# A change to a kernel

A Trainium2 kernel in raw Bass. Each change is traced through the code before it is run; then its result is given, and at the end why.

## The inputs

From the reference program:

~~~python
D_MODEL = 1024
BATCH = 1
SEQ = 512
DEPTH = 1
CHUNK = 64
N_META = 16
SB_HEADS = 4
SB_HEAD_DIM = 64
SB_WIDTH = SB_HEADS * SB_HEAD_DIM
SSM_WIDTH = D_MODEL // 2
SSM_GROUP = 16
SSM_GROUPS = SSM_WIDTH // SSM_GROUP
SSM_STATE = 64
FFN_DIM = ((8 * D_MODEL // 3 + 127) // 128) * 128
CONV_WIDTH = 3
Q_BLOCK = 128
N_BRANCH = 2
IN_WIDTH = 3 * SB_WIDTH + SSM_WIDTH + N_BRANCH * D_MODEL
RMS_EPS = 1e-6
DT_MIN = 1e-3
DT_MAX = 1e-1
A_RE_MAX = -1e-4
kernel_name = "hybrid_stickbreak_s5_convffn"
_drawn_inputs = setup_inputs
def setup_inputs(seed: int = 0) -> dict:
    key = jax.random.key(seed)
    ks = jax.random.split(key, 24)
    f32 = jnp.float32
    nrm = lambda k, shape, s: (jax.random.normal(k, shape, f32) * s).astype(f32)
    n_idx = jnp.arange(SSM_STATE, dtype=f32)
    log_step = jax.random.uniform(ks[8], (DEPTH, SSM_GROUPS), f32,
                                  math.log(DT_MIN), math.log(DT_MAX))
    return {
        "x": nrm(ks[0], (BATCH, SEQ, D_MODEL), 1.0),
        "meta_tokens": nrm(ks[1], (N_META, D_MODEL), 1.0),
        "norm1_g": 1.0 + nrm(ks[2], (DEPTH, D_MODEL), 0.01),
        "w_in": nrm(ks[3], (DEPTH, D_MODEL, IN_WIDTH), D_MODEL ** -0.5),
        "q_norm_g": 1.0 + nrm(ks[4], (DEPTH, SB_HEAD_DIM), 0.01),
        "k_norm_g": 1.0 + nrm(ks[5], (DEPTH, SB_HEAD_DIM), 0.01),
        "ssm_a_re": -0.5 * (1.0 + nrm(ks[6], (DEPTH, SSM_GROUPS, SSM_STATE), 0.01)),
        "ssm_a_im": math.pi * n_idx + nrm(ks[7], (DEPTH, SSM_GROUPS, SSM_STATE), 0.01),
        "ssm_log_step": log_step,
        "ssm_b_re": nrm(ks[9], (DEPTH, SSM_GROUPS, SSM_STATE, SSM_GROUP), (2 * SSM_GROUP) ** -0.5),
        "ssm_b_im": nrm(ks[10], (DEPTH, SSM_GROUPS, SSM_STATE, SSM_GROUP), (2 * SSM_GROUP) ** -0.5),
        "ssm_c_re": nrm(ks[11], (DEPTH, SSM_GROUPS, SSM_GROUP, SSM_STATE), (2 * SSM_STATE) ** -0.5),
        "ssm_c_im": nrm(ks[12], (DEPTH, SSM_GROUPS, SSM_GROUP, SSM_STATE), (2 * SSM_STATE) ** -0.5),
        "ssm_d": nrm(ks[13], (DEPTH, SSM_GROUPS, SSM_GROUP), 1.0),
        "w_glu": nrm(ks[14], (DEPTH, SSM_WIDTH, SSM_WIDTH), SSM_WIDTH ** -0.5),
        "b_glu": nrm(ks[15], (DEPTH, SSM_WIDTH), 0.01),
        "w_attn_proj": nrm(ks[16], (DEPTH, SB_WIDTH, D_MODEL), SB_WIDTH ** -0.5),
        "w_ssm_proj": nrm(ks[17], (DEPTH, SSM_WIDTH, D_MODEL), SSM_WIDTH ** -0.5),
        "w_o": nrm(ks[18], (DEPTH, D_MODEL, D_MODEL), D_MODEL ** -0.5),
        "norm2_g": 1.0 + nrm(ks[19], (DEPTH, D_MODEL), 0.01),
        "w_up": nrm(ks[20], (DEPTH, D_MODEL, 2 * FFN_DIM), D_MODEL ** -0.5),
        "conv_w": nrm(ks[21], (DEPTH, CONV_WIDTH, 2 * FFN_DIM), CONV_WIDTH ** -0.5),
        "conv_b": nrm(ks[22], (DEPTH, 2 * FFN_DIM), 0.01),
        "w_down": nrm(ks[23], (DEPTH, FFN_DIM, D_MODEL), FFN_DIM ** -0.5),
    }
def setup_inputs(seed=0):
    import zlib
    import numpy as np
    out = dict(_drawn_inputs(seed))
    spreads = {}
    factors = {'norm1_g': 8.0,
     'q_norm_g': 8.0,
     'k_norm_g': 8.0,
     'ssm_a_re': 64.0,
     'ssm_a_im': 40.408,
     'ssm_log_step': 40.328,
     'ssm_b_re': 57.776,
     'ssm_b_im': 57.92,
     'ssm_c_re': 57.32,
     'ssm_c_im': 57.576,
     'b_glu': 58.151,
     'norm2_g': 31.598,
     'conv_b': 32.596}
    for name, (base, spread) in spreads.items():
        noise = np.random.default_rng([zlib.crc32(name.encode()), seed]).standard_normal(out[name].shape)
        drawn = base * np.exp(spread * noise) if base else spread * noise
        out[name] = __import__('jax').numpy.asarray(drawn.astype(out[name].dtype))
    for name, factor in factors.items():
        out[name] = (out[name] * factor).astype(out[name].dtype)
    return out
~~~

## The kernel

This version passes the check below. Parts that the changes do not touch are left out, as marked.

~~~python
from contextlib import ExitStack
import concourse.bass as bass
from concourse import mybir
F32 = mybir.dt.float32
F32R = mybir.dt.float32r
BF16 = mybir.dt.bfloat16
ALU = mybir.AluOpType
ACT = mybir.ActivationFunctionType
P = 128
D = 1024
SEQ = 512
META = 16
L = META + SEQ
LATE0 = 12
LL = L - LATE0
# ... lines 16 to 20 left out
GROUPS, GH, ST = 32, 16, 64
KS = SW // P
PAIRS = GROUPS // 2
# ... lines 24 to 28 left out
T8 = 8
NC = L // T8
RP = PAIRS // 4
ROUNDS = 4
# ... lines 33 to 45 left out
(S_STEP, S_MAG, S_SIN, S_SINH, S_COS, S_TH, S_LST, S_LRE, S_N, S_FR, S_FI, S_D2, S_D4, S_DEN, S_NR,
 S_T1, S_T2) = range(17)
U_SSM, U_K, U_V, U_Q, U_GATE, U_GLU, U_PROJ, U_WO, U_UP, U_DOWN, U_END = \
# ... lines 49 to 56 left out
HALVES = (slice(0, BANK_OFF[2]), slice(BANK_OFF[2], ATT_COLS))
# ... lines 58 to 68 left out
MOVES = {2: [("u_write", 0)], 3: [("u_write", 1)], 4: [("u_write", 2), ("u_read", 0)],
         5: [("u_write", 3), ("u_read", 1), ("toep", 0)], 10: [("y_write", 0), ("toep", 1)],
         11: [("u_read", 2)], 13: [("y_write", 1), ("toep", 2)], 14: [("u_read", 3)],
         16: [("y_write", 2), ("toep", 3)], 19: [("y_write", 3)], 20: [("y_read", 0)]}
ROW_ARE, ROW_AIM, ROW_STEP, ROW_SKIP = 0, 32, 64, 96
# ... lines 74 to 80 left out
def bank_cols(b):
    return slice(BANK_OFF[b], BANK_OFF[b] + BANK_COLS[b])
def shared_queries(region, other):
    return max(region[3], other[3]), min(region[4], other[4])
def hybrid_trunk(nc, x, meta_tokens, norm1_g, w_in, q_norm_g, k_norm_g, ssm_a_re, ssm_a_im,
                 ssm_log_step, ssm_b_re, ssm_b_im, ssm_c_re, ssm_c_im, ssm_d, w_glu, b_glu,
                 w_attn_proj, w_ssm_proj, w_o, norm2_g, w_up, conv_w, conv_b, w_down, out):
    u_dram = nc.dram_tensor("u_dram", (SW, T8, NC), F32, kind="Internal").ap()
    y_dram = nc.dram_tensor("y_dram", (SW, T8, NC), F32, kind="Internal").ap()
    ctx = ExitStack()
    with ctx:
        def alloc(stack, name, shape, dt=F32):
            return stack.enter_context(nc.sbuf_tensor(name, shape, dt))
        def sb(name, shape, dt=F32):
            return alloc(ctx, name, shape, dt)
        def sem(name):
            return ctx.enter_context(nc.semaphore(name))
        ps = ctx.enter_context(nc.psum_tensor("ps", [P, 8, 512], F32))
# ... lines 99 to 104 left out
        ident = sb("ident", [P, P])
# ... lines 106 to 110 left out
        stack = alloc(start, "stack", [P, 3, P])
# ... lines 112 to 115 left out
        gates = alloc(mix, "gates", [P, 16 * LL])
        ta, tb, sq0, sq1 = (gates[:, 16 * LL - (i + 1) * L:16 * LL - i * L] for i in range(4))
        sq = [sq0, sq1]
        hout_end = 16 * LL - 4 * L
        HOUT = 2 * RP * (T8 + 1) * GH
        vT = [gates[:, i * L:(i + 1) * L] for i in range(2)]
        gate = [gates[:, i * LL:(i + 1) * LL] for i in range(16)]
# ... lines 123 to 137 left out
        mask = alloc(mix, "mask", [P, P], BF16)
        mask_last = alloc(mix, "mask_last", [P, META], BF16)
        g1 = alloc(mix, "g1", [P, KD])
        early = ExitStack()
        turning = ExitStack()
        uy = alloc(turning, "uy", [P, 2, T8, NC])
        turning.close()
        mod = alloc(early, "mod", [P, 4, RP, NC])
        uc = alloc(early, "uc", [P, 2, 2 * RP, NC])
        given = ExitStack()
        braw = alloc(given, "braw", [P, 2, PAIRS, GH])
        given.close()
        yg = alloc(early, "yg", [P, 2 * RP, NC])
        rot = alloc(early, "rot", [P, 2, PAIRS, NC])
# ... lines 152 to 170 stand in the diff
        early.close()
        scr = ExitStack()
        under = ExitStack()
        yT = alloc(under, "yT", [P, KS, T8, NC])
        gh = alloc(under, "gh", [P, KS, L], F32R)
        gl = alloc(under, "gl", [P, KS, L], F32R)
        aw = alloc(under, "aw", [P, ATT_COLS])
        awh = alloc(under, "awh", [P, ATT_COLS], F32R)
        under.close()
        mh = alloc(scr, "mh", [P, KD, LL], F32R)
        ml = alloc(scr, "ml", [P, KD, LL], F32R)
        pad2 = alloc(scr, "pad2", [P, 3 * KS * L + 2 * ATT_COLS - 2 * KD * LL + 16])
        heads = ExitStack()
        awl = alloc(heads, "awl", [P, ATT_COLS], F32R)
# ... lines 185 to 210 left out
        unit_done = sem("unit_done")
        drained = sem("drained")
        par_in = sem("par_in")
        stk_in = sem("stk_in")
# ... lines 215 to 232 left out
        rb_set = sem("rb_set")
        small_a = sem("small_a")
        small_v = sem("small_v")
        ct_set = sem("ct_set")
        pw_set = sem("pw_set")
        b_set = sem("b_set")
# ... lines 239 to 245 left out
        kern_out = [sem(f"kern_out{i}") for i in range(ROUNDS)]
        u_out = [sem(f"u_out{i}") for i in range(ROUNDS)]
        u_in = [sem(f"u_in{i}") for i in range(ROUNDS)]
        y_out = [sem(f"y_out{i}") for i in range(ROUNDS)]
# ... lines 250 to 279 left out
        gate_raw = sem("gate_raw")
# ... lines 281 to 315 left out
        def psum2(bank, width, part=slice(0, P)):
# ... lines 317 to 319 left out
        def linker(eng, link):
            count = [0]
            def wait_for(ins):
                count[0] += 1
                ins.then_inc(link, 1)
                eng.wait_ge(link, count[0])
            return wait_for
        def both(ap):
            return ap[:, 0], ap[:, 1]
        def cmul(eng, link, o, a, b, t):
            link(eng.tensor_tensor(o[0], a[0], b[0], ALU.mult))
            link(eng.tensor_tensor(t, a[1], b[1], ALU.mult))
            link(eng.tensor_tensor(o[0], o[0], t, ALU.subtract))
            link(eng.tensor_tensor(o[1], a[0], b[1], ALU.mult))
            link(eng.tensor_tensor(t, a[1], b[0], ALU.mult))
            link(eng.tensor_tensor(o[1], o[1], t, ALU.add))
        def extend_turns(eng, link, j, t):
            n = 1 << j
            w = min(n, NC - n)
            shape = [P, PAIRS, w]
            cmul(eng, link, [rot[:, c, :, n:n + w] for c in range(2)],
# ... lines 341 to 357 stand in the diff
            def in_cols(c0):
                return w_in[0].rearrange("(k p) c -> p k c", p=P)[:, :, c0:c0 + P]
            def load(slot, parts):
                at = 0
                for src in parts:
                    n = src.shape[1] * src.shape[2]
                    sp.dma_start(raw[slot][:, at:at + n].rearrange("p (k c) -> p k c", c=src.shape[2]),
                                 src).then_inc(raw_in[slot], 16)
                    at += n
            def halved(src):
                k = src.shape[1]
                return [src[:, 0:(k + 1) // 2, :], src[:, (k + 1) // 2:k, :]]
            def source(unit):
# ... lines 371 to 395 left out
            sp.dma_start(xtok[META:TT_ROWS, 0, :], x[0, 0:TT_ROWS - META, :]).then_inc(x_in[0], 16)
            sp.dma_start(xtok[0:META, 0, :], meta_tokens).then_inc(x_in[0], 16)
            rest = x[0, TT_ROWS - META:SEQ, :].rearrange("(i p) d -> p i d", p=TT_ROWS)
            for i in range(2):
                sp.dma_start(xtok[0:TT_ROWS, 1 + i, :], rest[:, i, :]).then_inc(x_in[1], 16)
            sp.dma_start(xtok[0:TT_ROWS, 3:NTT, :], rest[:, 2:NTT - 1, :]).then_inc(x_in[2], 16)
            load(0, source(0))
            load(1, source(1))
            for c, (b_in, c_in) in enumerate(((ssm_b_re, ssm_c_re), (ssm_b_im, ssm_c_im))):
                sp.dma_start(braw[:, c], b_in[0].rearrange("(r g) p h -> (g p) r h", g=2))\
                    .then_inc(bc_in, 16)
                for d in range(2):
                    sp.dma_start(cdup[:, c, :, d, :],
                                 c_in[0].rearrange("(t g) h p -> (g h) t p", g=8)).then_inc(bc_in, 16)
            rows = [(stack[:, 1, :], conv_w[0].rearrange("j (m c) -> (j m) c", c=P)[0:P, :]),
                    (stack[0:4, 2, :], conv_w[0].rearrange("j (m c) -> (j m) c", c=P)[P:P + 4, :]),
                    (stack[4:48, 2, :], conv_b[0].rearrange("(m c) -> m c", c=P)),
                    (stack[48:56, 2, :], norm2_g[0].rearrange("(m c) -> m c", c=P)),
                    (stack[56:60, 2, :], b_glu[0].rearrange("(m c) -> m c", c=P)),
                    (stack[60:61, 2, 0:DH], q_norm_g), (stack[60:61, 2, DH:P], q_norm_g),
                    (stack[61:62, 2, 0:DH], k_norm_g), (stack[61:62, 2, DH:P], k_norm_g)]
            for dst, src in rows:
                sp.dma_start(dst, src).then_inc(par_in, 16)
            def u_write(r):
                sp.wait_ge(drained, r + 1)
                sp.dma_start(u_dram[r * P:(r + 1) * P], uy[:, r % 2]).then_inc(u_out[r], 16)
            def u_read(r):
                sp.wait_ge(u_out[r], 16)
                if r >= 2:
                    sp.wait_ge(y_ps, r - 1)
                src = u_dram[r * P:(r + 1) * P].rearrange("(g h) j c -> j h g c", h=GH)
                for j in range(T8):
# ... lines 428 to 434 stand in the diff
                for j in range(T8):
                    sp.dma_start(dst[j], yg[GH * j:GH * (j + 1)]).then_inc(y_out[r], 16)
            def y_read(_):
                for r in range(ROUNDS):
                    sp.wait_ge(y_out[r], 16 * T8)
                sp.wait_ge(st_set, ROUNDS)
                sp.wait_ge(y_ps, ROUNDS)
                sp.dma_start(yT[:], y_dram.rearrange("(r p) j c -> p r j c", p=P)).then_inc(y_in, 16)
            move = {"u_write": u_write, "u_read": u_read, "toep": toep_move, "y_write": y_write,
                    "y_read": y_read}
            for done in range(U_UP - 2):
                sp.wait_ge(lo_ready, done + 1)
                load((done + 2) % 2, source(done + 2))
                for name, r in MOVES.get(done, []):
                    move[name](r)
            with sp.Fori(0, KF) as f:
                for part in range(2):
                    sp.wait_ge(lo_ready, f * 2 + (U_UP - 1 + part))
                    load(part, up_source(f, part))
            def store(m, s):
                sp.wait_ge(yt_set, m + 1)
                dst = out[0].rearrange("(t p) c -> p t c", p=P)[:, :, bass.ds(m * P, P)]
                sp.dma_start(dst, yt[s][:]).then_inc(out_done[s], 16)
            def down_load(m):
                for half in range(2):
                    sp.wait_ge(lo_ready, m * 2 + (U_DOWN - 1 + half))
# ... lines 461 to 463 left out
            with sp.Fori(1, KD // 2) as mm:
# ... lines 465 to 469 left out
            for s in range(2):
                sp.wait_ge(out_done[s], 16 * KD // 2)
        @block.gpsimd
        def _(pool):
            link = linker(pool, pool_link)
            pool.memset(stack[:, 0, :], 0.0).then_inc(stack_zero, 1)
            link(pool.memset(ident[:], 0.0))
            link(pool.affine_select(out=ident[:], in_=ident[:], compare_op=ALU.not_equal, fill=1.0,
# ... lines 478 to 483 left out
            link(pool.memset(bpair[:], 0.0))
# ... lines 485 to 489 left out
            link(pool.memset(toep[:], 0.0))
# ... lines 491 to 508 left out
            def square(o, a):
                o, a = en[:, o], en[:, a]
                t = tmp(3, PAIRS)
# ... lines 512 to 515 left out
            pool.wait_ge(small_v, 3)
            pool.tensor_copy(en[:, 1, 0], sm[:, S_COS, :])
            link(pool.tensor_copy(en[:, 1, 1], sm[:, S_SIN, :]))
# ... lines 519 to 521 left out
            def input_map(r):
                if r:
                    pool.wait_ge(g_t, r)
                pr = slice(r * RP, (r + 1) * RP)
                shape = [P, RP, T8, GH]
                cmul(pool, link, both(g_in),
                     [pw[:, c, 0:T8, pr].rearrange("p n r -> p r n").unsqueeze(3)
                      .broadcast_to(shape) for c in range(2)],
                     [bb[:, c, pr, :].unsqueeze(2).broadcast_to(shape) for c in range(2)],
                     tmp(RP, T8, GH))
                pool.nop().then_inc(g_ready, 1)
            def output_map(r):
                if r >= 2:
                    pool.wait_ge(y_ps, r - 1)
                pr = slice(r * RP, (r + 1) * RP)
                shape = [P, RP, T8 + 1, GH]
                a = [pw[:, c, :, pr].rearrange("p n r -> p r n").unsqueeze(3).broadcast_to(shape)
                     for c in range(2)]
                b = [ct[:, c, pr, :].unsqueeze(2).broadcast_to(shape) for c in range(2)]
                t = tmp(RP, T8 + 1, GH)
                o = both(hout[r % 2])
                link(pool.tensor_tensor(o[0], a[0], b[0], ALU.mult))
                link(pool.tensor_tensor(t, a[1], b[1], ALU.mult))
                link(pool.tensor_tensor(o[0], o[0], t, ALU.add))
                link(pool.tensor_tensor(o[1], a[0], b[1], ALU.mult))
# ... lines 547 to 563 stand in the diff
            link(pool.memset(tri, -1.0))
            link(pool.tensor_copy(negones[:], tri))
            link(pool.affine_select(out=tri, in_=tri, compare_op=ALU.is_ge, fill=0.0,
                                    base=0, pattern=[[-1, P]], channel_multiplier=1))
            link(pool.tensor_copy(negtri[:], tri))
            link(pool.tensor_copy(ident_bf[:], ident[:]))
            link(pool.memset(mask[:], NEG))
            link(pool.affine_select(out=mask[:], in_=mask[:], compare_op=ALU.is_ge, fill=0.0,
                                    base=0, pattern=[[-1, P]], channel_multiplier=1))
            first = Q_LAST - KEY0[4]
            link(pool.memset(mask_last[:], 0.0))
            link(pool.affine_select(out=mask_last[:], in_=mask_last[:], compare_op=ALU.is_ge,
                                    fill=NEG, base=-first, pattern=[[0, META]],
                                    channel_multiplier=1))
# ... lines 578 to 581 left out
            for unit in range(U_PROJ):
                for name, i in STEPS.get(unit, []):
                    if name == "prep" and 1 <= i < ROUNDS - 1:
                        input_map(i + 1)
                        output_map(i + 1)
                    if name == "readout" and i + 1 == ROUNDS:
                        pool.wait_ge(y_ps, ROUNDS)
                        pool.wait_ge(yg_set, ROUNDS)
                        for part, i in ((slice(DH, P), 0), (slice(0, DH), 1)):
# ... lines 591 to 593 left out
            for m in range(KD):
                pool.wait_ge(m_gated, m + 1)
                pool.tensor_tensor(ma[m % 2][:], ma[m % 2][:], mb[m % 2][:], ALU.add)\
                    .then_inc(m_sum, 1)
            for m in range(KD):
# ... lines 599 to 601 left out
                else:
                    pool.wait_ge(h_acc, m)
                    pool.tensor_tensor(acc[:], acc[:], sqh[m % 2][:], ALU.add).then_inc(h_acc, 1)
# ... lines 605 to 612 left out
        @block.scalar
        def _(act):
            link = linker(act, act_link)
            def split(unit, slot, n):
                act.wait_ge(raw_in[slot], (unit - slot) * 16 + 32)
                if not isinstance(unit, int) or unit >= 2:
                    act.wait_ge(unit_done, unit - 1)
                act.activation(hi[slot][:, 0:n * P], raw[slot][:, 0:n * P], ACT.Copy)\
                    .then_inc(hi_ready, 1)
            act.dma_start(gain[:], norm1_g[0].rearrange("(m c) -> m c", c=P)).then_inc(gain_in, 16)
            act.dma_start(lst[ROW_STEP:ROW_STEP + PAIRS, :],
                          ssm_log_step[0].rearrange("(r g) -> r g", g=2)).then_inc(stk_in, 16)
            act.wait_ge(stack_zero, 1)
            act.dma_start(stack[ROW_ARE:ROW_ARE + PAIRS, 0, :],
# ... lines 627 to 642 stand in the diff
            for k in range(KD):
                act.wait_ge(xt_ps, k + 1)
                act.activation(halves(hT[:, k], HL), psum2(4 + 2 * (k % 2), HL), ACT.Copy)\
                    .then_inc(xt_copied, 1)
                act.activation(halves(xh[:, k], HL), psum2(4 + 2 * (k % 2), HL), ACT.Copy,
# ... lines 648 to 653 stand in the diff
                link(act.activation(rb[:], kT[:, 0], ACT.Ln))
                act.activation(rb[:], rb[:], ACT.Exp, scale=-0.5).then_inc(rb_a, 1)
            def norm(i):
                is_k, t, _ = norm_of(i)
                w = L if is_k else LL
                act.wait_ge(ss_v, i + 1)
                link(act.activation(ta[:, 0:w], tb[:, 0:w], ACT.Ln))
                act.activation(ta[:, 0:w], ta[:, 0:w], ACT.Exp, scale=-0.5).then_inc(rs_a, 1)
            def prep(r):
                act.wait_ge(g_t, r + 1)
# ... lines 664 to 671 stand in the diff
                act.activation(vh[:, 0:4, c0:c0 + P],
                               ps[:, 4, :].rearrange("p (k c) -> p k c", c=P), ACT.Copy)
                act.activation(vh[:, 4, c0:c0 + P], ps[:, 5, 0:P], ACT.Copy).then_inc(vh_set, 1)
            def readout(r):
                act.preload_act_table_set("gelu_apprx_tanh_and_others")
                act.wait_ge(y_ps, r + 1)
                if r:
                    act.wait_ge(y_out[r - 1], 16 * T8)
# ... lines 680 to 687 stand in the diff
                    head_q(0)
                    head_q(1)
            def head_k(t):
                act.wait_ge(normed, 4)
                if t:
                    act.wait_ge(z_ps, 2 * t)
                act.activation(kh[:], kT[:, t], ACT.Copy).then_inc(kh_set, 1)
            def head_q(h):
                if h >= 2:
                    act.wait_ge(z_ps, h - 1)
                part = slice(DH * (h % 2), DH * (h % 2) + DH)
                act.activation(qzh[h % 2][part, :], qT[part, h // 2, 0:LL], ACT.Copy)\
                    .then_inc(qh_set, 1)
            def scores(h):
# ... lines 702 to 707 left out
                for cols_ in HALVES:
                    ins = act.activation(aw[:, cols_], aw[:, cols_], ACT.Exp, scale=-1.0)
# ... lines 710 to 717 left out
            def suffix(h):
# ... lines 719 to 724 left out
                for b in range(4):
                    ins = act.activation(aw[:, bank_cols(b)], ps[:, 4 + b, 0:BANK_COLS[b]], ACT.Exp)
# ... lines 727 to 729 left out
            def values(h):
                act.wait_ge(av_ps, h + 1)
                part = slice(DH * (h % 2), DH * (h % 2) + DH)
# ... lines 733 to 736 left out
            def gelu(i):
                if i == 0:
                    act.wait_ge(y_in, 16)
                for r in (2 * i, 2 * i + 1):
                    act.activation(gh[:, r].rearrange("p (c j) -> p c j", j=T8),
# ... lines 742 to 746 left out
            def evacuate(unit):
                if U_K <= unit < U_V or U_Q <= unit < U_GATE:
                    i = unit - U_K if unit < U_V else unit - U_Q + 2
                    is_k, t, _ = norm_of(i)
                    dst, w = (kT, L) if is_k else (qT, LL)
# ... lines 752 to 754 left out
                    act.activation(sq[i % 2][:, 0:w], dst[:, t, 0:w], ACT.Square)\
# ... lines 756 to 795 left out
            for m in range(KD):
# ... lines 797 to 802 left out
                act.activation(xh[:, m, 0:LL], hT[:, m, LATE0:L], ACT.Copy,
                               scale=cols[:, COL_N2 + m:COL_N2 + m + 1]).then_inc(zh_set, 1)
# ... lines 805 to 807 left out
            act.activation(rb[:, 0:LL], rb[:, 0:LL], ACT.Exp, scale=-0.5).then_inc(r2_a, 1)
# ... lines 809 to 813 left out
            def up(f, s, tiles=KD):
                for part in range(2):
# ... lines 816 to 820 left out
                    act.activation(cv[s][:, part], ut[s][:, part, 2:2 + SEQ], ACT.Identity,
                                   bias=cols[:, bass.ds(m + COL_CB, 1)],
                                   scale=cols[:, bass.ds(m + COL_CW, 1)]).then_inc(cv_a, 1)
# ... lines 824 to 856 left out
        def _(dve):
# ... lines 858 to 863 left out
            def newton(r, v, t, factor=1.0):
                link(dve.tensor_tensor(t, r, r, ALU.mult))
                link(dve.tensor_tensor(t, t, v, ALU.mult))
                link(dve.tensor_scalar(t, t, -0.5 * factor, 1.5 * factor, ALU.mult, ALU.add))
                return dve.tensor_tensor(r, r, t, ALU.mult)
            dve.wait_ge(stk_in, 16 * STK_DMAS)
            sr = slice(ROW_STEP, ROW_STEP + PAIRS)
            dve.tensor_copy(stack[sr, 0, :].rearrange("r (g p) -> r g p", g=2),
                            lst[sr].unsqueeze(2).broadcast_to([PAIRS, 2, ST]))\
# ... lines 873 to 875 left out
            link(dve.tensor_copy(colc[:], ps[:, 0, 0:P]))
# ... lines 877 to 881 left out
            def add_square(k):
# ... lines 883 to 885 left out
                else:
                    dve.wait_ge(x_acc, k)
                    dve.tensor_tensor(qT[:, 0], qT[:, 0], kT[:, k % 2], ALU.add)\
                       .then_inc(x_acc, 1)
            def s(i):
                return sm[:, i, :]
            def tt(o, a, b, op):
                link(dve.tensor_tensor(s(o), s(a), s(b), op))
            are = colc[:, ROW_ARE:ROW_ARE + PAIRS]
            aim = colc[:, ROW_AIM:ROW_AIM + PAIRS]
            dve.tensor_scalar(s(S_LRE), are, A_RE_MAX, None, ALU.min).then_inc(small_v, 1)
            dve.wait_ge(small_v, 1)
            dve.wait_ge(small_a, 1)
            link(dve.tensor_tensor(s(S_LST), s(S_LRE), s(S_STEP), ALU.mult))
            link(dve.tensor_tensor(s(S_TH), aim, s(S_STEP), ALU.mult))
            link(dve.tensor_scalar(s(S_N), s(S_TH), 1.0 / TWO_PI, ROUND_MAGIC, ALU.mult, ALU.add))
            link(dve.tensor_scalar(s(S_N), s(S_N), ROUND_MAGIC, None, ALU.subtract))
            for c in (CW1, CW2, CW3):
                link(dve.scalar_tensor_tensor(s(S_TH), s(S_N), -c, s(S_TH), ALU.mult, ALU.add))
            dve.tensor_scalar(s(S_TH), s(S_TH), PI_BELOW, -PI_BELOW, ALU.min, ALU.max)\
               .then_inc(small_v, 1)
            split(0, 0, KD)
            dve.wait_ge(g1_set, 1)
            for k in range(KD):
                x_lo(k)
                if k:
                    add_square(k - 1)
                if k == 4:
                    split(1, 1, KD)
            add_square(KD - 1)
            tt(S_T1, S_LRE, S_LRE, ALU.mult)
# ... lines 917 to 928 stand in the diff
            dve.wait_ge(masks_set, 2)
            link(dve.tensor_tensor(pw[:, 0, 1, :], s(S_MAG), s(S_COS), ALU.mult))
            link(dve.tensor_tensor(pw[:, 1, 1, :], s(S_MAG), s(S_SIN), ALU.mult))
            link(dve.tensor_scalar(s(S_NR), pw[:, 0, 1, :], 1.0, None, ALU.subtract))
            tt(S_T1, S_NR, S_LRE, ALU.mult)
            link(dve.tensor_tensor(s(S_T2), pw[:, 1, 1, :], aim, ALU.mult))
            tt(S_FR, S_T1, S_T2, ALU.add)
            link(dve.tensor_tensor(s(S_T1), pw[:, 1, 1, :], s(S_LRE), ALU.mult))
            link(dve.tensor_tensor(s(S_T2), s(S_NR), aim, ALU.mult))
            tt(S_FI, S_T1, S_T2, ALU.subtract)
            tt(S_FR, S_FR, S_DEN, ALU.mult)
            link(dve.tensor_tensor(s(S_FI), s(S_FI), s(S_DEN), ALU.mult))
            tt(S_D2, S_MAG, S_MAG, ALU.mult)
            tt(S_D4, S_D2, S_D2, ALU.mult)
            dve.tensor_tensor(s(S_D2), s(S_D4), s(S_D4), ALU.mult).then_inc(small_v, 1)
            dve.wait_ge(small_v, 3)
            def powers(_):
                for n in (1, 2, 4):
                    at = [pw[:, c, n:n + 1, :].broadcast_to([P, n, PAIRS]) for c in range(2)]
                    t = uc[:, 1].rearrange("p g c -> p (g c)")[:, 0:n * PAIRS]
                    cmul(dve, link, [pw[:, c, n + 1:2 * n + 1, :] for c in range(2)],
                         [pw[:, c, 1:n + 1, :] for c in range(2)], at,
                         t.rearrange("p (n r) -> p n r", r=PAIRS))
                dve.nop().then_inc(pw_set, 1)
            def b_factor(_):
                dve.wait_ge(bc_in, 16 * BC_DMAS)
                f = [sm[:, c, :].unsqueeze(2).broadcast_to([P, PAIRS, GH]) for c in (S_FR, S_FI)]
                t = uc[:, 1].rearrange("p g c -> p (g c)")[:, 0:PAIRS * GH]
# ... lines 957 to 963 stand in the diff
            def turns(_):
                dve.wait_ge(rot_set, 1)
                t = yg[:].rearrange("p g c -> p (g c)")
                for j in (4, 5, 6):
                    extend_turns(dve, link, j, t)
                link(dve.tensor_copy(decay[:, :, 1:NC], sm[:, S_D2, :].unsqueeze(2)
                                     .broadcast_to([P, PAIRS, NC - 1])))
            def spread(_):
                dve.wait_ge(rb_ps, 1)
                dve.tensor_scalar(halves(kT[:, 0], HL), psum2(6, HL), 1.0 / D, EPS, ALU.mult,
                                  ALU.add).then_inc(rb_v, 1)
                dve.wait_ge(rb_a, 1)
                newton(rb[:], kT[:, 0], kT[:, 1]).then_inc(rb_set, 1)
                dve.wait_ge(rb_set, 1)
            def columns(i):
# ... lines 979 to 983 left out
                for c in range(2):
                    src = ps[:, 4 + c, :].rearrange("p (r g h) -> p r g h", g=2, h=GH)
                    for g in range(2):
                        part = slice(ST * g, ST * g + ST)
                        ins = dve.tensor_scalar(ct[part, c], src[part, :, g, :], 1.0 - 2.0 * c,
                                                None, ALU.mult)
                ins.then_inc(ct_set, 1)
            def norm(i):
                is_k, tile, _ = norm_of(i)
                w = HL if is_k else HLL
                dst = (kT if is_k else qT)[:, tile, 0:2 * w]
                g = cols[:, (COL_KG if is_k else COL_QG):][:, 0:1]
                dve.wait_ge(ss_ps, i + 1)
                dve.tensor_scalar(halves(tb[:, 0:2 * w], w), psum2(4, w), 1.0 / DH, EPS, ALU.mult,
                                  ALU.add).then_inc(ss_v, 1)
                dve.wait_ge(rs_a, i + 1)
                link(newton(ta[:, 0:2 * w], tb[:, 0:2 * w], sq[i % 2][:, 0:2 * w],
                            1.0 if is_k else DH ** -0.5))
                dve.scalar_tensor_tensor(dst, dst, g, ta[:, 0:2 * w], ALU.mult, ALU.mult)\
                   .then_inc(normed, 1)
# ... lines 1004 to 1013 stand in the diff
                cos, sin = rot[:, 0, pr, :], rot[:, 1, pr, :]
                re, im = (ps[:, 4 + c, 0:RP * NC].rearrange("p (r c) -> p r c", c=NC)
                          for c in range(2))
                m = [mod[:, i] for i in range(4)]
                flat = [x_.rearrange("p r c -> p (r c)") for x_ in m]
                dve.wait_ge(st_ps, r + 1)
                if r == 0:
                    for u in u_out:
                        dve.wait_ge(u, 16)
                dve.tensor_tensor(m[0], re, cos, ALU.mult)
                dve.tensor_tensor(m[1], im, sin, ALU.mult)
                dve.tensor_tensor(m[2], im, cos, ALU.mult)
                dve.tensor_tensor(m[3], re, sin, ALU.mult).then_inc(st_read, 1)
                dve.wait_ge(st_read, r + 1)
                dve.tensor_tensor(m[0], m[0], m[1], ALU.add)
                link(dve.tensor_tensor(m[2], m[2], m[3], ALU.subtract))
                dec = decay[:, pr, :].rearrange("p r c -> p (r c)")
                dve.tensor_tensor_scan(flat[1], dec, flat[0], 0.0, ALU.mult, ALU.add)
                link(dve.tensor_tensor_scan(flat[3], dec, flat[2], 0.0, ALU.mult, ALU.add))
# ... lines 1033 to 1036 left out
                def forward(c, op):
                    for g in range(2):
                        part = slice(ST * g, ST * g + ST)
# ... lines 1040 to 1045 left out
                forward(1, ALU.add).then_inc(st_set, 1)
            def turn_v(t):
                dve.wait_ge(vh_set, t + 1)
                c = slice(P * t, P * t + P)
# ... lines 1050 to 1053 left out
            def readout(r):
                if r == ROUNDS - 1:
# ... lines 1056 to 1062 left out
            def head_q(h):
                dve.wait_ge(qh_set, h + 1)
                part = slice(DH * (h % 2), DH * (h % 2) + DH)
# ... lines 1066 to 1068 left out
            def scores(h):
                for i in range(2):
                    dve.wait_ge(z_ln, 2 * h + i + 1)
                    for b in (2 * i, 2 * i + 1):
                        o = bank_cols(b)
                        ins = dve.scalar_tensor_tensor(aw[:, o], ps[:, 4 + b, 0:BANK_COLS[b]], 0.0,
                                                       aw[:, o], ALU.max, ALU.add)
# ... lines 1076 to 1089 left out
            def values(h):
                dve.wait_ge(ath_set, h + 1)
                part = slice(DH * (h % 2), DH * (h % 2) + DH)
# ... lines 1093 to 1098 left out
            def by_chunk(ap):
                return ap.rearrange("p (c j) -> p c j", j=T8)
# ... lines 1101 to 1116 left out
            def evacuate(unit):
                dve.wait_ge(unit_done, unit + 1)
                b = 2 * (unit % 2)
                if unit < U_K:
                    if unit >= 2:
                        dve.wait_ge(u_out[unit - 2], 16)
                    dst = uy[:, unit % 2].rearrange("p j (k c) -> p k c j", k=2)
                    for k in range(2):
                        ins = dve.tensor_tensor(dst[:, k], by_chunk(ps[:, b + k, 0:HL]),
# ... lines 1126 to 1130 left out
                if unit < U_V:
                    dst = kT[:, unit - U_K]
                elif unit < U_Q:
                    dst = vT[unit - U_V]
                elif unit < U_GATE:
                    dst = qT[:, unit - U_Q, 0:LL]
                else:
                    dst = gate[gate_of(unit)]
                dve.tensor_tensor(halves(dst, w), psum2(b, w),
# ... lines 1140 to 1187 left out
            for m in range(KD):
# ... lines 1189 to 1191 left out
                dve.tensor_tensor(halves(hT[:, m, LATE0:L], HLL), psum2(2 * (m % 2), HLL),
                                  halves(hT[:, m, LATE0:L], HLL), ALU.add).then_inc(h_set, 1)
# ... lines 1194 to 1197 left out
            dve.tensor_scalar(halves(nv[:], HLL), psum2(4, HLL), 1.0 / D, EPS, ALU.mult, ALU.add)\
# ... lines 1199 to 1208 left out
            def up(f, s_, tiles=KD):
                for part in range(2):
# ... lines 1211 to 1216 left out
                    for tap in (1, 2):
# ... lines 1218 to 1222 left out
                        dve.scalar_tensor_tensor(cv[s_][:, part],
                                                 ut[s_][:, part, 2 + tap:2 + tap + SEQ], w,
                                                 cv[s_][:, part], ALU.mult, ALU.add)\
# ... lines 1226 to 1236 left out
            def down(m, s_):
# ... lines 1238 to 1243 left out
                dve.tensor_tensor(yo[s_][:], ps[:, s_, :],
                                  hT[:, bass.ds(m, 1), META:L].rearrange("p a c -> p (a c)"),
                                  ALU.add).then_inc(y_add, 1)
# ... lines 1247 to 1254 left out
        def _(pe):
# ... lines 1256 to 1277 left out
            pe.wait_ge(stk_in, 16 * STK_DMAS)
            pe.wait_ge(gain_in, 16)
            pe.transpose(ps[:, 0, 0:P], stack[:, 0, :], ident[:])
            pe.transpose(ps[:, 0, P:P + KD], gain[:], ident[0:KD, 0:KD]).then_inc(cols_t, 1)
            rows = slice(0, TT_ROWS)
            for n, x_sem in ((32, x_in[0]), (32, x_in[1]), (16, x_in[2])):
                pe.wait_ge(x_sem, n)
            for k in range(KD):
# ... lines 1286 to 1289 left out
                for i in range(NTT):
                    c0 = (i % 3) * TT_ROWS
                    ins = pe.transpose(ps[:, b + i // 3, c0:c0 + TT_ROWS],
                                       xtok[rows, i, k * P:(k + 1) * P], ident[rows, rows])
# ... lines 1294 to 1300 left out
            def columns(i):
                if i:
                    pe.wait_ge(par_in, 16 * PAR_DMAS)
                    pe.transpose(ps[:, 6, 0:P], stack[:, 1, :], ident[:])
                    n2 = NCOLS - P
                    pe.transpose(ps[:, 6, P:P + n2], stack[0:n2, 2, :], ident[0:n2, 0:n2])\
# ... lines 1307 to 1309 left out
                for c in range(2):
                    for t in range(4):
                        ins = pe.transpose(ps[:, 4 + c, t * P:(t + 1) * P],
                                           cdup[:, c, t].rearrange("p d s -> p (d s)"), ident[:])
# ... lines 1314 to 1316 left out
                w = HL if is_k else HLL
                pe.wait_ge(sq_ready, i + 1)
                for c in range(2):
                    ins = pe.matmul(ps[:, 4 + c, 0:w], blocks[:], sq[i % 2][:, c * w:(c + 1) * w],
                                    start=True, stop=True)
                ins.then_inc(ss_ps, 1)
            def prep(r):
                pe.wait_ge(g_ready, r + 1)
                for c in range(2):
                    for i in range(RP):
                        ins = pe.transpose(ps[:, 4 + c, i * P:(i + 1) * P],
                                           g_in[:, c, i].rearrange("p j h -> p (j h)"), ident[:])
                ins.then_inc(g_t, 1)
# ... lines 1330 to 1336 stand in the diff
                ins.then_inc(k_ps, 1)
            def state(r):
                pe.wait_ge(win_set, r + 1)
                pe.wait_ge(u_in[r], 16 * T8)
                for g in range(2 * RP):
                    part = slice(ST * (g % 2), ST * (g % 2) + ST)
                    for c in range(2):
                        w0 = (g // 2) * P + ST * (g % 2)
                        ins = pe.matmul(ps[part, 4 + c, (g // 2) * NC:(g // 2 + 1) * NC],
                                        win[:, c, w0:w0 + ST], uc[:, r % 2, g, :],
# ... lines 1347 to 1353 stand in the diff
                    pe.matmul(o, toep[:, g, :], uc[:, r % 2, g, :], start=True, stop=False)
                    for c in range(2):
                        ins = pe.matmul(o, hout[r % 2][:, c, g // 2, 1:T8 + 1, :]
                                        .rearrange("p i h -> p (i h)"),
                                        xst[:, c, g % 2, g // 2, :], start=False, stop=c == 1)
                ins.then_inc(y_ps, 1)
            def turn_v(t):
                pe.wait_ge(drained, U_V + t + 1)
                for kb in range(5):
                    ins = pe.transpose(ps[:, 4 + kb // 4, (kb % 4) * P:(kb % 4 + 1) * P],
                                       vT[t][:, KEY0[kb]:KEY0[kb] + P], ident[:])
                ins.then_inc(v_t, 1)
            def scores(h):
# ... lines 1367 to 1426 left out
            def run(name, i):
# ... lines 1428 to 1438 left out
                if name == "columns" and i == 0:
                    used45[:] = [(ct_set, 1)]
# ... lines 1441 to 1462 left out
            for unit in range(U_PROJ):
# ... lines 1464 to 1466 left out
                if unit == 0:
                    pe.wait_ge(small_v, 1)
# ... lines 1469 to 1533 left out
            def turn(m, s):
# ... lines 1535 to 1537 left out
                for t in range(4):
                    ins = pe.transpose(ps[:, 4 + s, t * P:(t + 1) * P], yo[s][:, t * P:(t + 1) * P],
                                       ident[:])
# ... lines 1541 to 1563 left out
_INS = ["x", "meta_tokens", "norm1_g", "w_in", "q_norm_g", "k_norm_g", "ssm_a_re", "ssm_a_im",
        "ssm_log_step", "ssm_b_re", "ssm_b_im", "ssm_c_re", "ssm_c_im", "ssm_d", "w_glu", "b_glu",
# ... lines 1566 to 1581 left out
~~~

## The check

Each version is built for the chip and then run in the instruction-level simulator with its race detector on. The run must end, and the outputs must be finite and agree with the reference within bounds. A version can fail by a data race, a semaphore race, a deadlock, NaN or inf, wrong values, a read of memory that it has not written, or a refusal by the build. The simulator fills memory that was never written with NaN and refuses most reads of bytes that still belong to an earlier tile. The race detector takes semaphore waits and drains, with what follows from them, as order. Queue order serves between TensorE's matmuls and transposes, except in the row-tile case below; on another engine it does not order a compute instruction's write after an earlier compute instruction's read, whatever the distance. It also counts as data races, when nothing orders them, two engines on one PSUM bank and 32-partition quadrant, reads included; two matmuls from different row tiles of one tiling mode into one bank and quadrant; and two Pool instructions in which different Q7 cores both read or both write the same 16 partitions, the cores being counted from each operand's start partition. A wait on an engine's compute instruction covers its earlier compute instructions. Most reads of SBUF or PSUM bytes last written under another tensor's name are refused, padding included.

## Change 1, to the kernel above

~~~diff
--- before.py
+++ after.py
@@ -152,19 +152,18 @@
         decay = alloc(early, "decay", [P, PAIRS, NC])
         g_in = alloc(early, "g_in", [P, 2, RP, T8, GH])
         win = alloc(early, "win", [P, 2, RP * P])
-        hout = [alloc(early, "hout", [P, 2, RP, T8 + 1, GH]),
-                gates[:, hout_end - HOUT:hout_end]
-                .rearrange("p (c r n h) -> p c r n h", c=2, r=RP, h=GH)]
-        kern = alloc(early, "kern", [2 * GH, RP, P])
+        hout = [gates[:, hout_end - (i + 1) * HOUT:hout_end - i * HOUT]
+                .rearrange("p (c r n h) -> p c r n h", c=2, r=RP, h=GH) for i in range(2)]
+        kern = alloc(early, "kern", [GH, 2 * RP, P])
         toep = alloc(early, "toep", [P, 2 * RP, P])
         xst = alloc(early, "xst", [P, 2, 2, RP, NC])
-        skip_i = alloc(early, "skip_i", [2 * GH, PAIRS, GH])
+        skip_i = alloc(early, "skip_i", [GH, GROUPS, GH])
         colc = alloc(early, "colc", [P, P])
         sm = alloc(early, "sm", [P, 17, PAIRS])
         pw = alloc(early, "pw", [P, 2, T8 + 1, PAIRS])
         en = alloc(early, "en", [P, 7, 2, PAIRS])
         bb = alloc(early, "bb", [P, 2, PAIRS, GH])
-        bpair = alloc(early, "bpair", [P, 2, PAIRS, 2 * GH])
+        bpair = alloc(early, "bpair", [P, 2, PAIRS, 3 * GH])
         ct = alloc(early, "ct", [P, 2, PAIRS, GH])
         pt = alloc(early, "pt", [P, RP * (T8 + 1) * GH])
         lst = alloc(early, "lst", [P, 2])
@@ -341,17 +340,15 @@
                  [rot[:, c, :, 0:w] for c in range(2)],
                  [en[:, j, c].unsqueeze(2).broadcast_to(shape) for c in range(2)],
                  t[:, 0:PAIRS * w].rearrange("p (r c) -> p r c", c=w))
-        def move_taps(eng, r, parity):
+        def move_taps(eng, r):
             eng.wait_ge(kern_set, r + 1)
             if r:
                 eng.wait_ge(y_ps, r)
             eng.wait_ge(masks_set, 3)
-            dst = toep[:].rearrange("p (r g) c -> p r g c", g=2)
             for j in range(T8):
                 p0 = GH * (T8 - 1 - j)
-                eng.dma_start(dst[p0:p0 + GH, :, parity, GH * j:P],
-                              kern[GH * parity:GH * (parity + 1), :, 0:P - GH * j])\
-                   .then_inc(kern_out[r], 16)
+                eng.dma_start(toep[p0:p0 + GH, :, GH * j:P],
+                              kern[:, :, 0:P - GH * j]).then_inc(kern_out[r], 16)
         block = ctx.enter_context(nc.Block())
         @block.sync
         def _(sp):
@@ -428,7 +425,7 @@
                     p0 = GH * (T8 - 1 - j)
                     sp.dma_start(uc[p0:p0 + GH, r % 2], src[j]).then_inc(u_in[r], 16)
             def toep_move(r):
-                move_taps(sp, r, 0)
+                move_taps(sp, r)
             def y_write(r):
                 sp.wait_ge(yg_set, r + 1)
                 dst = y_dram[r * P:(r + 1) * P].rearrange("(g h) j c -> j h g c", h=GH)
@@ -547,17 +544,17 @@
                 link(pool.tensor_tensor(t, a[1], b[0], ALU.mult))
                 link(pool.tensor_tensor(o[1], o[1], t, ALU.subtract))
                 pool.nop().then_inc(h_ready, 1)
-            pool.wait_ge(pw_set, 1)
-            pool.wait_ge(b_set, 1)
-            input_map(0)
-            pool.wait_ge(ct_set, 1)
-            output_map(0)
             for j in range(6):
                 square(j + 1, j)
                 if j < 4:
                     extend_turns(pool, link, j, pt)
             pool.nop().then_inc(rot_set, 1)
             pool.wait_ge(rot_set, 1)
+            pool.wait_ge(pw_set, 1)
+            pool.wait_ge(b_set, 1)
+            input_map(0)
+            pool.wait_ge(ct_set, 1)
+            output_map(0)
             input_map(1)
             output_map(1)
             tri = pt[:, 0:P]
@@ -627,16 +624,11 @@
                           ssm_a_re[0].rearrange("(r g) p -> r (g p)", g=2)).then_inc(stk_in, 16)
             act.dma_start(stack[ROW_AIM:ROW_AIM + PAIRS, 0, :],
                           ssm_a_im[0].rearrange("(r g) p -> r (g p)", g=2)).then_inc(stk_in, 16)
-            act.dma_start(stack[ROW_SKIP:ROW_SKIP + PAIRS, 0, 0:2 * GH],
-                          ssm_d[0].rearrange("(r g) h -> r (g h)", g=2)).then_inc(stk_in, 16)
+            act.dma_start(stack[ROW_SKIP:ROW_SKIP + GROUPS, 0, 0:GH], ssm_d[0])\
+                .then_inc(stk_in, 16)
             act.preload_act_table_set("natural_log_exp_and_others")
             act.wait_ge(small_v, 1)
             act.activation(sm[:, S_STEP, :], colc[:, ROW_STEP:ROW_STEP + PAIRS], ACT.Exp)\
-                .then_inc(small_a, 1)
-            act.wait_ge(small_v, 2)
-            act.activation(sm[:, S_MAG, :], sm[:, S_LST, :], ACT.Exp)
-            act.activation(sm[:, S_SIN, :], sm[:, S_TH, :], ACT.Sin)
-            act.activation(sm[:, S_SINH, :], sm[:, S_TH, :], ACT.Sin, scale=0.5)\
                 .then_inc(small_a, 1)
             split(0, 0, KD)
             act.wait_ge(g1_set, 1)
@@ -648,6 +640,12 @@
                                scale=g1[:, k:k + 1]).then_inc(xh_set, 1)
                 if k == 4:
                     split(1, 1, KD)
+                if k == 5:
+                    act.wait_ge(small_v, 2)
+                    act.activation(sm[:, S_MAG, :], sm[:, S_LST, :], ACT.Exp)
+                    act.activation(sm[:, S_SIN, :], sm[:, S_TH, :], ACT.Sin)
+                    act.activation(sm[:, S_SINH, :], sm[:, S_TH, :], ACT.Sin, scale=0.5)\
+                        .then_inc(small_a, 1)
             act.preload_act_table_set("natural_log_exp_and_others")
             def spread(_):
                 act.wait_ge(rb_v, 1)
@@ -664,8 +662,6 @@
                 for c in range(2):
                     ins = act.activation(win[:, c], ps[:, 4 + c, :], ACT.Copy)
                 ins.then_inc(win_set, 1)
-                if r == 0:
-                    move_taps(act, 0, 1)
             def turn_v(t):
                 act.wait_ge(v_t, t + 1)
                 c0 = P * t
@@ -680,8 +676,6 @@
                 act.activation(yg[:].rearrange("p (b g) c -> p b (g c)", b=2), psum2(6, HL),
                                ACT.Gelu_apprx_tanh).then_inc(yg_set, 1)
                 act.preload_act_table_set("natural_log_exp_and_others")
-                if r + 1 < ROUNDS:
-                    move_taps(act, r + 1, 1)
                 if r == ROUNDS - 1:
                     act.wait_ge(qz_zero, 1)
                     head_k(0)
@@ -917,12 +911,10 @@
             link(dve.tensor_tensor(s(S_T2), aim, aim, ALU.mult))
             tt(S_DEN, S_T1, S_T2, ALU.add)
             link(dve.reciprocal(s(S_DEN), s(S_DEN)))
-            two = slice(0, 2 * GH)
-            same = sm[two, S_NR, 0:GH]
-            link(dve.tensor_tensor(same, ident[two, 0:GH], ident[two, GH:2 * GH], ALU.add))
-            link(dve.tensor_tensor(skip_i[:], same.unsqueeze(1).broadcast_to([2 * GH, PAIRS, GH]),
-                                   colc[two, ROW_SKIP:ROW_SKIP + PAIRS].unsqueeze(2)
-                                   .broadcast_to([2 * GH, PAIRS, GH]), ALU.mult))
+            link(dve.tensor_tensor(skip_i[:], ident[0:GH, 0:GH].unsqueeze(1)
+                                   .broadcast_to([GH, GROUPS, GH]),
+                                   colc[0:GH, ROW_SKIP:ROW_SKIP + GROUPS].unsqueeze(2)
+                                   .broadcast_to([GH, GROUPS, GH]), ALU.mult))
             dve.wait_ge(small_a, 2)
             tt(S_T1, S_SINH, S_SINH, ALU.mult)
             link(dve.tensor_scalar(s(S_COS), s(S_T1), -2.0, 1.0, ALU.mult, ALU.add))
@@ -957,7 +949,7 @@
                 cmul(dve, link, both(bb), both(braw), f, t.rearrange("p (r h) -> p r h", h=GH))
                 for g in range(2):
                     part = slice(ST * g, ST * g + ST)
-                    ins = dve.tensor_copy(bpair[part, :, :, GH * g:GH * (g + 1)], bb[part])
+                    ins = dve.tensor_copy(bpair[part, :, :, 2 * GH * g:2 * GH * g + GH], bb[part])
                     if g == 0:
                         link(ins)
                 ins.then_inc(b_set, 1)
@@ -1004,10 +996,14 @@
             def prep(r):
                 dve.wait_ge(k_ps, r + 1)
                 if r:
-                    dve.wait_ge(kern_out[r - 1], 32 * T8)
-                link(dve.tensor_copy(kern[:], ps[0:2 * GH, 6, :].rearrange("h (r c) -> h r c", c=P)))
+                    dve.wait_ge(kern_out[r - 1], 16 * T8)
+                for g in range(2):
+                    ins = dve.tensor_copy(kern[:].rearrange("h (r g) c -> h g r c", g=2)[:, g],
+                                          ps[2 * GH * g:2 * GH * g + GH, 6, :]
+                                          .rearrange("h (r c) -> h r c", c=P))
+                link(ins)
                 dve.tensor_tensor(kern[:, :, 0:GH], kern[:, :, 0:GH],
-                                  skip_i[:, RP * r:RP * (r + 1), :], ALU.add)\
+                                  skip_i[:, 2 * RP * r:2 * RP * (r + 1), :], ALU.add)\
                    .then_inc(kern_set, 1)
             def state(r):
                 pr = slice(r * RP, (r + 1) * RP)
@@ -1330,7 +1326,7 @@
                 pe.wait_ge(h_ready, r + 1)
                 for i in range(RP):
                     for c in range(2):
-                        ins = pe.matmul(ps[0:2 * GH, 6, i * P:(i + 1) * P],
+                        ins = pe.matmul(ps[0:3 * GH, 6, i * P:(i + 1) * P],
                                         bpair[:, c, r * RP + i, :],
                                         hout[r % 2][:, c, i, 0:T8, :].rearrange("p i h -> p (i h)"),
                                         start=c == 0, stop=c == 1)
@@ -1347,7 +1343,7 @@
                                         start=True, stop=True)
                 ins.then_inc(st_ps, 1)
             def readout(r):
-                pe.wait_ge(kern_out[r], 32 * T8)
+                pe.wait_ge(kern_out[r], 16 * T8)
                 pe.wait_ge(st_set, r + 1)
                 for g in range(2 * RP):
                     o = ps[:, 6 + g // 4, (g % 4) * NC:(g % 4 + 1) * NC]
~~~

### Trace

1. Diff inventory, in order.
 - `hout`: both buffers become slices of `gates`.
 - `kern` becomes [16, 8, 128], `skip_i` [16, 32, 16], and `bpair` has 48 last columns instead of 32.
 - `move_taps` loses `parity`. It now makes 8 DMAs per round into `toep`, on `kern_out[r]`, and SP is its only caller.
 - Pool runs the `square`/`extend_turns` loop before `input_map(0)` and `output_map(0)`.
 - ScalarE loads `ssm_d` as [32, 16] into `stack`, moves the MAG/SIN/SINH block to k == 5, and loses both `move_taps` calls.
 - DVE builds `skip_i` from `ident[0:16, 0:16]`, fills `bpair` at columns 0 and 32, and copies `kern` from PSUM partitions 0 and 32.
 - PE writes `ps[0:48, 6]`, and `readout` waits for `16 * T8`.

2. Space. Per partition, `hout[0]` frees 2·4·9·16·4 = 4608 bytes. `kern` grows 2048→4096, `skip_i` 1024→2048 and `bpair` 4096→6144, which is 5120 in all. The early stack grows by 512 bytes. The growth is small and the total cannot be formed from the printed lines.

3. Aliasing of the early stack with later tensors. `yT` spans bytes 0–8448 from the early base, which is exactly `mod` plus `uc`. `gh` and `gl` run to 25344, over `yg`, `rot`, `decay` and part of `g_in`. None of these moved. The tensors from `kern` onward did move, and they lie under `awh`, `awl` and what follows. ScalarE's first head work follows `y_ps` = 4 in `readout(3)`, when `kern`, `toep`, `xst` and `hout` are dead. Which name lies under which changes, but their deaths all come before that point.

4. `hout` addresses. LL = 516 and L = 528, so `hout_end` = 8256 − 2112 = 6144 and HOUT = 1152. `hout[0]` is columns 4992:6144 and `hout[1]` is 3840:4992. `vT` holds 0:1056 and `ta..sq1` hold 6144:8256, so neither overlaps. The two buffers do not overlap each other. Both stay under the name `gates`, so no foreign-name read arises.

5. Do gate evacuations reach `hout` while it is live? `gate[7]` is 3612:4128 and `gate[8]` is 4128:4644. These are newly under `hout[1]`, which lives until `readout(3)`. `gate[9]` (4644:5160) straddles both buffers, and 10 and 11 lie under `hout[0]`, which lives until `readout(2)`. The store is `dst = gate[gate_of(unit)]`. The bodies of `gate_of` and `STEPS`, and the lines before the store, are left out. If gates 7 and 8 come last, nothing collides. If they come early, DVE overwrites live data. The printed lines show no collision, so this remains the open risk.

6. Pool writes of `hout`. `output_map(2)` waits `y_ps >= 1` and `output_map(3)` waits `y_ps >= 2`. Those waits cover the last readers of each slot, `readout(0)` and `readout(1)`. Closed for the pool side.

7. Tap geometry. `bpair` is memset whole by Pool, and DVE waits `masks_set >= 2` before its copies. Group 0 fills columns 0:16 on partitions 0:64; group 1 fills 32:48 on partitions 64:128. Columns 16:32 remain zero. The matmul has 48 output rows and `ps[0:3 * GH, 6, ...]` has 48. A row of 4·128 fp32 is one 2 KiB bank. `start=c == 0` opens each block and c = 1 closes it, so no two groups are open at once in the bank.

8. DVE copies. For g = 0 the source is partitions 0:16, and for g = 1 it is 32:48, a legal quadrant start. `kern` viewed as "h g r c" and indexed `[:, g]` gives [16, 4, 128], matching the source. Kernel index 2r+g is the global group within the round. Is the first copy covered when only the last is linked? A wait on an engine's compute instruction covers its earlier compute instructions, so yes. The add reads `skip_i[:, 8r:8r+8, :]`; for r = 3 this is 24:32, inside 32.

9. Bank 6, quadrant 1 is newly used by the taps. DVE reads it after `k_ps >= r+1`. The other printed users of bank 6, such as the readout and the second columns transpose, span all partitions, and PE's tap writes share their existing bank sequence. Guards inside left-out PE lines cannot be quoted.

10. Skip term. `stack[96:128, 0, 0:16]` receives `ssm_d[0]` of [32, 16]. After the transpose, `colc[h, 96 + g]` = d[g, h]. The product with `ident[0:16, 0:16]` puts d on the diagonal of lag zero for each group. The DMA count on `stk_in` is still one for this block, and the slice ends exactly at row 128.

11. Toeplitz DMAs. For j = 0, p0 = 112 and the columns are 0:128; for j = 7, p0 = 0 and the columns are 112:128 from `kern` 0:16. Shapes agree at [16, 8, 128−16j]. Each round raises `kern_out[r]` by 8·16 = 128. DVE waits `16 * T8` for r−1 and PE waits `16 * T8` for r, so every old 32·T8 wait seen is changed. All increments come from SP's DMAs and the wait is for the full total, so no partial count is relied on. The Trainium skill's DMA page requires the full increment before data is taken as landed, and this does.

12. Could SP block? `toep_move(r)` waits `kern_set >= r+1` and `y_ps >= r`, the same conditions its parity-0 half had. Moves happen at done = 5, 10, 13 and 16. No new edge appears, and the ScalarE edges vanish.

13. Removed ScalarE waits on `kern_set`, `y_ps` and `masks_set`. Win writes still follow `g_t`, which comes after the previous state matmuls on PE. `yg` still follows `y_ps` and `y_out[r-1]`. No printed ScalarE access leans on the dropped waits.

14. ScalarE move to k == 5. `small_v` reaches 2 before DVE enters its x_lo loop, and it needs only `small_a` = 1, whose increment remains. DVE asks for `small_a >= 2` after its loop. Its writes meanwhile go to T1, T2 and DEN, not to LST, TH, MAG, SIN or SINH. No cycle and no race. `S_NR` no longer holds `same`, and it is written later before use.

15. Pool reorder. The squares and turns need `small_v >= 3`, already waited. Temporaries in `pt` are serialised by `link`. DVE's `turns` waits `rot_set`, which now comes sooner. `input_map(0)` still waits `pw_set` and `b_set`, and `output_map(0)` waits `ct_set`; those producers need nothing that Pool issues later. Closed.

16. Forecast. Shapes, counts and waits agree everywhere they can be followed. The riskiest new access is `hout[1]` at columns 3840:4992, over `gate[7]` and `gate[8]`. Pool's own reuse is closed by `pool.wait_ge(y_ps, r - 1)`, while the gate order is in left-out lines. If it fails, an unordered DVE write against a PE read is the likely form. A pass is more likely.

Verdict before the run: it passes the check (chance of passing: 77 in 100).

### Result

The version failed with a data race.

~~~text
RaceCondition: Single-core race (core 0)
READ(gates) without proper synchronization with prior op WRITE(gates) which is DVE instruction #249, but this READ is only synchronized with DVE instructions through #248.
Prior Instruction I-2051 : DVE TensorTensor wait:S[unit_done]>=18 out=[dt.float32@gates_set+3612:[[8256, 128], [1, 516]]] in=[dt.float32@ps_set+1024:[[4096, 128], [512, 2], [1, 258]], dt.float32@rb_set+12:[[528, 128], [1, 516]]] op=AluOpType.mult  update:S[gate_raw]++1
Current Instruction I-3902 :  PE Matmult out=[dt.float32@ps_set+3072:[[4096, 128], [1, 66]]] in=[dt.float32@xst_set:[[1056, 128], [1, 66]], dt.float32@gates_set+3856:[[8256, 128], [1, 128]]] start_tensor_calc=False stop_tensor_calc=False tile_size=(128, 128) tile_position=(0, 0) 
~~~

## Trying a fix

Step 5's open risk: the DVE write at 3612, after `unit_done>=18`, is `gate[7]`; the PE read at 3856 lies in `hout[1]`, likely `readout(3)`. The slot used last needs the old columns 4992:6144, so the two slices must swap.

~~~diff
--- before.py
+++ after.py
@@ -153,5 +153,5 @@
         g_in = alloc(early, "g_in", [P, 2, RP, T8, GH])
         win = alloc(early, "win", [P, 2, RP * P])
-        hout = [gates[:, hout_end - (i + 1) * HOUT:hout_end - i * HOUT]
+        hout = [gates[:, hout_end - (2 - i) * HOUT:hout_end - (1 - i) * HOUT]
                 .rearrange("p (c r n h) -> p c r n h", c=2, r=RP, h=GH) for i in range(2)]
         kern = alloc(early, "kern", [GH, 2 * RP, P])
~~~

`hout[1]` returns to 4992:6144, where the passing kernel read it through round 3. `hout[0]` takes 3840:4992, and its last reader is `readout(2)`, likely issued before unit 17 ends, since `MOVES` spaces rounds three units apart; `unit_done` then covers that reader. Counts and space stay the same. The remaining risk is the left-out `gate_of` order for gate 8, or a later fault hidden by the first. A pass is more likely. Chance of passing: 84 in 100.

The patched version passed the check.

The run confirms that the swap of the two `hout` slices removes the race; the patched version was not run on a chip. The patch cures the overlap in time, adds no wait and keeps both slices in `gates`. "must swap" is too strong: a separate allocation for `hout[1]` would also end the overlap, at 4608 more bytes per partition, if the space allows, which the printed lines do not show. That `readout(2)` precedes the end of unit 17 was a guess at left-out lines.

## Why change 1 failed

A slot laid over a result buffer is safe while its last reader is ordered before the store that first fills its columns. This follows from the shared bytes: the store waits for `unit_done`, which covers PE work issued before that unit ends and nothing later. Before the change, the slot of rounds 1 and 3 lay over nothing below `gate[9]`, and the slot of rounds 0 and 2 had its own allocation.

By the code a chip is harmed too (not run). The engines are independent, as the Trainium skill's architecture page states, and two live values share bytes. Where the gate store lands first, `readout` multiplies gate values in place of its output map, and the SSM output comes out wrong.

The trace in hindsight. Step 5 found the exact overlap, `gate[7]` under `hout[1]`, and rightly called it open, since `gate_of` and `STEPS` are left out. Step 16 still turned it into a probable pass, though nothing had closed it.

The printed code gave a hint of the order. The units likely run SSM 4, K 2, V 2, Q 2, so `U_GATE` would be 10 and, with gates in order, `gate[7]` is unit 17. `MOVES` gives `16: [("y_write", 2), ("toep", 3)]` and `19: [("y_write", 3)]`, so `readout(3)` likely falls around units 17 to 19. The old slot began at 4992, clear of everything below `gate[9]`, likely unit 19. Moving the buffer of rounds 1 and 3 down brought the first conflict about two units earlier.

Step 6 checked Pool against PE on `hout`; its `y_ps` wait does not order DVE's gate store.

To carry over. When double buffers move into a region that later results fill in ascending order, pair each slot's last reading round with the unit that first overwrites its columns. Swapping the slots can be the whole difference between a race and a pass.
